# A change to a kernel

A Trainium2 kernel in Tile. Each change is traced through the code before it is run; then its result is given, and at the end why.

## The inputs

From the reference program:

~~~python
D_MODEL = 1024
BATCH = 1
SEQ = 512
DEPTH = 2
N_EVEN = (DEPTH + 1) // 2
N_ODD = DEPTH // 2
EPS = 1e-6
ROPE_THETA = 10000.0
BLOCK = 128
A_HEADS = 8
A_KV_HEADS = 2
A_GROUP = A_HEADS // A_KV_HEADS
A_HEAD_DIM = D_MODEL // 16
A_WINDOW = 128
A_WIDTH = A_HEADS * A_HEAD_DIM
A_KV_WIDTH = A_KV_HEADS * A_HEAD_DIM
B_WIDTH = D_MODEL // 2
POOL_WINDOWS = (2, 4, 8, 16)
B_GROUPS = len(POOL_WINDOWS)
B_GROUP_DIM = B_WIDTH // B_GROUPS
EVEN_IN = A_WIDTH + 2 * A_KV_WIDTH + B_WIDTH
C_HEADS = 8
C_NOPE = 64
C_ROPE = 32
C_VDIM = 64
C_Q_RANK = D_MODEL // 4
C_KV_RANK = D_MODEL // 8
C_WIDTH = C_HEADS * C_VDIM
D_WIDTH = D_MODEL // 2
D_BLOCKS = 8
D_BLOCK_DIM = D_WIDTH // D_BLOCKS
CONV_WIDTH = 4
LRU_C = 8.0
ODD_IN = C_Q_RANK + C_KV_RANK + C_ROPE + 2 * D_WIDTH
D_FF = 4 * D_MODEL
F32 = jnp.float32
DEPTH_2 = 1
PLE_DIM = 256
D_MIX = D_MODEL
HEAD_DIM = 64
RMS_EPS = 1e-6
CONV_W = D_MIX // 4
CONV_K = 3
NSA_HEADS = 6
NSA_KV_HEADS = 2
NSA_GROUP = NSA_HEADS // NSA_KV_HEADS
def setup_inputs(seed=0):
    out = dict(first_inputs(seed))
    for name, value in second_inputs(seed + 1).items():
        if name != "x":
            out[name + "_2"] = value
    return out
def setup_inputs(seed=0):
    import zlib
    import numpy as np
    out = dict(_drawn_inputs(seed))
    spreads = {}
    factors = {'e_norm_mix': 4.451,
     'e_sink': 8.0,
     'e_pool_scale': 4.474,
     'o_norm_mix': 3.407,
     'o_g_cq': 8.0,
     'o_g_ckv': 8.0,
     'o_conv_b': 10.306,
     'o_lru_ba': 64.0,
     'o_lru_bx': 64.0,
     'final_norm': 7.958,
     'conv_b_2': 28.294,
     'norm_mlp': 6.632,
     'norm_mix_2': 5.162,
     'cmp_pe_2': 23.27,
     'p_2': 8.0,
     'w_ple_gate_2': 8.0,
     'w_ple_proj_2': 8.0}
    for name, (base, spread) in spreads.items():
        noise = np.random.default_rng([zlib.crc32(name.encode()), seed]).standard_normal(out[name].shape)
        drawn = base * np.exp(spread * noise) if base else spread * noise
        out[name] = __import__('jax').numpy.asarray(drawn.astype(out[name].dtype))
    for name, factor in factors.items():
        out[name] = (out[name] * factor).astype(out[name].dtype)
    return out
~~~

## The kernel

This version passes the check below. Parts that the changes do not touch are left out, as marked.

~~~python
import math
from contextlib import ExitStack
import numpy as np
import concourse.bass as bass
import concourse.tile as tile
from concourse import mybir
from concourse._compat import with_exitstack
F32 = mybir.dt.float32
F32R = mybir.dt.float32r
BF16 = mybir.dt.bfloat16
AF = mybir.ActivationFunctionType
ALU = mybir.AluOpType
# ... lines 13 to 15 left out
T = 512
D = 1024
# ... lines 18 to 21 left out
_PRM = (
    ("e_norm", 8), ("o_norm", 8), ("n_mlp0", 8), ("n_mlp1", 8), ("n_fin", 8),
    ("n_mix2", 8), ("n_fin2", 8), ("pscale", 4), ("g_cq", 2), ("g_ckv", 1),
    ("cw", 16), ("cb", 4), ("ba", 8), ("bx", 8), ("lam", 8),
# ... lines 26 to 33 left out
_CST = (
    ("ident", 128), ("perm", 128), ("icnt", 64), ("v_cmp", 4),
    ("cos64", 512), ("sin64", 512), ("tqe", 512), ("tqo", 512), ("tk", 512),
# ... lines 37 to 47 left out
def _wadd(name, cols):
    _WT[name] = len(_WN)
    _WN.append((name, cols))
# ... lines 51 to 101 left out
def _layout(inp):
# ... lines 103 to 135 left out
    for d in range(2):
        for t, nm in enumerate(("o_lru_wa", "o_lru_wx")):
            for c in range(4):
                for s in range(2):
                    lru[64 * s:64 * s + 64, c * 4 + d * 2 + t, 64 * s:64 * s + 64] = \
                        f[nm][0, d, 2 * c + s]
    w["lru"] = lru.reshape(P, 2048)
    uq = f["o_w_uq"][0]
    for i in range(2):
        blocks = []
        for hd in range(4 * i, 4 * i + 4):
            nope, rp = ar(96 * hd, 96 * hd + 64), ar(96 * hd + 64, 96 * hd + 96)
            rot = np.roll(rp, -16)
            blocks.append(np.concatenate([rp, rot, nope] if hd % 2 else [nope, rp, rot]))
# ... lines 150 to 190 left out
    put("ba", _vec(f["o_lru_ba"][0]))
    put("bx", _vec(f["o_lru_bx"][0]))
# ... lines 193 to 201 left out
def _constants():
# ... lines 203 to 227 left out
    put("tk", np.concatenate([cs[:64], sn[:64]]))
    ic = np.zeros((4, 2, 8))
    for g, wd in enumerate((2, 4, 8, 16)):
        tt = np.arange(T)
        cnt = np.clip(tt + wd // 2, 0, T) - np.clip(tt - wd // 2, 0, T)
# ... lines 233 to 249 left out
_TUNE = {
    "a": dict(slack=2, gc=0.3, gt=-0.6, gw=-0.5, low=1, lat=0.1, wide=1, mm=4, sc=2, tr=5, av=2, ahead=3,
              streams=3, share=0.1),
    "b": dict(slack=0.5, gc=0.4, gt=0, gw=0, low=4, lat=0.15, wide=2, mm=4, sc=4, tr=4, av=2),
    "c": dict(slack=4, gc=0, gt=-0.4, gw=0.6, low=4, lat=0.1, wide=2, mm=4, sc=4, tr=3, av=2, ahead=7,
              streams=2, share=0, pf=2, rl=3),
    "d": dict(slack=0.5, gc=0.4, gt=0, gw=0, low=4, lat=0.15, wide=2, mm=4, sc=4, tr=4, av=2),
    "e": dict(slack=6, gc=0.4, gt=0, gw=0, low=10, lat=0.1, wide=2, mm=5, sc=2, tr=3, av=3, ahead=4,
              streams=1, share=0.1),
    "f": dict(slack=0.5, gc=0.3, gt=-1, gw=0, low=6, lat=0.1, wide=2, mm=4, sc=3, tr=4, av=3, ahead=6,
              streams=2, share=0, pf=1, rl=3),
}
class _Task:
    def __init__(self, gen, low):
        self.gen, self.low, self.due, self.done = gen, low, 0.0, False
class _Engine:
# ... lines 266 to 269 left out
    def cost(self, name, a, k):
# ... lines 271 to 274 left out
        if self.kind == "S":
            us = 0.06 + n / 1090.0 + (0.09 if "accum_out" in k else 0.0)
            fn = str(a[2]).split(".")[-1]
            tab = {"Exp": "e", "Tanh": "e", "Sigmoid": "s", "Sqrt": "q"}.get(fn)
# ... lines 279 to 303 left out
class _Flow:
# ... lines 305 to 312 left out
    def go(self, gen, low=False):
        t = _Task(gen, low)
        t.due = self.now + 0.1
        self.tasks.append(t)
        return t
    def chains(self):
        self.pump()
        for t in [t for t in self.tasks if not t.low] + [t for t in self.tasks if t.low]:
            if t.due <= self.now and not (t.low and max(e.free for e in self.engines) > self.now + self.low):
                self.last = 0.0
                try:
                    d = next(t.gen)
                    if d == "low":
                        t.low = True
# ... lines 327 to 386 left out
    live = list(gens)
# ... lines 388 to 402 left out
def tile_hybrid(ctx: ExitStack, tc: tile.TileContext, wt, xT, pT, prm_d, cst_d, out):
# ... lines 404 to 408 left out
    go = fl.go
    V, S, G = (_Engine(fl, e, k) for e, k in ((nc.vector, "V"), (nc.scalar, "S"), (nc.gpsimd, "G")))
    fl.engines = (V, S, G)
    cons = ctx.enter_context(tc.tile_pool(name="cons", bufs=1))
# ... lines 413 to 423 left out
    def blk(name="b", dt=F32, n=T):
        return bp.tile([P, TB], dt, tag="b", bufs=NB, name=uid(name))[:, 0:n]
    def small(n, name="s", dt=F32):
        return sp.tile([P, n], dt, tag=f"s{n}", bufs=24, name=uid(name))
    held = dict(mm=0, sc=0, tr=0, av=0)
# ... lines 429 to 435 left out
        return pp.tile([P, T], F32, tag="ps", bufs=8, name=uid(tag))
# ... lines 437 to 444 left out
    def give(tag):
        banks.append(max(fl.now, fl.last) + 0.1)
# ... lines 447 to 472 left out
    def copy(out, src, scale=None):
        n, ps = width(out), src.space == PSUM
        sc = 1.0 if scale is None else scale
        e = first((S, 0.06 + n / 1090.0), *(() if ps else ((G, 0.07 + n * 0.00117 + fl.gc),)))
        if e is S:
            S.activation(out, src, AF.Copy, scale=sc)
        else:
            G.tensor_scalar(out, src, sc, 1.0, op0=ALU.mult, op1=ALU.mult)
    def tt(op, out, a, b, bias=None):
        n = width(out)
        if PSUM in (a.space, b.space):
            e = V
        else:
            e = first((V, 0.07 + n / 960.0), (G, 0.07 + n * 0.00227 + (fl.gt if bias is None else bias)))
        e.tensor_tensor(out, a, b, op=op)
    NRAW, NSPLIT, AHEAD = 4, 4, 3
    units, order = {}, []
    class Unit:
# ... lines 491 to 499 left out
        def load(self):
# ... lines 501 to 507 left out
            self.at.append(wl["dma"] + 2.0)
# ... lines 509 to 538 left out
        def split(self):
# ... lines 540 to 546 left out
            for (c0, c1), t in zip(self.parts, self.at):
# ... lines 548 to 551 left out
                tt(ALU.subtract, self.lo[:, c0:c1], r[:, c0:c1], f(self.hi[:, c0:c1]), fl.gw)
# ... lines 553 to 565 left out
    def plan(*names):
        for nm in names:
            for i in range((_WN[_WT[nm]][1] + 1023) // 1024):
                order.append(unit(nm, i))
    ahead = []
    def keep_ahead(n, *names):
        us = iter([unit(nm, i) for nm in names for i in range((_WN[_WT[nm]][1] + 1023) // 1024)])
        def chain():
            for u in us:
                if u.task is None and u.raw is None:
                    ahead.append(u)
                    yield from u.keep()
        for _ in range(n):
            go(chain(), low=True)
    def pump():
# ... lines 581 to 593 left out
        for i, u in enumerate(order[:AHEAD]):
            if u.kept is not None:
                continue
            if u.task is None and wl["split"] + wl["due"] < NSPLIT and u.raw is not None and u.at[0] <= fl.now \
                    and (i == 0 or max(S.free, V.free) <= fl.now + fl.slack):
# ... lines 599 to 604 left out
        def at(self, c, n, keep=False):
# ... lines 606 to 624 left out
    for c in range(NC):
        x.append(blk("x"))
        (nc.scalar if c == 0 else nc.sync).dma_start(x[c], xT[:, c, :])
        wl["dma"] = max(wl["dma"], fl.now) + 0.73
        x_at.append(wl["dma"] + 2.0)
# ... lines 630 to 642 left out
    def PR(name, i=0, n=1):
        o, w = _PO[name]
        return prm[:, o + i:o + i + n]
# ... lines 646 to 651 left out
    def masks(*names):
        ts = [C(nm, 512) for nm in names]
        yield 18.0
        for nm, t in zip(names, ts):
            o = {"m_lo": 128, "m_d4": 640, "m_d16": 1152}[nm]
# ... lines 657 to 665 left out
        ps = pp.tile([P, T], F32, tag="ps", bufs=8, name="warm")
# ... lines 667 to 669 left out
    S.activation(nhalf[:, 0:1], onec, AF.Copy, scale=-0.5)
    def split_ps(ps, hi, lo, scale=None):
        copy(hi, ps, scale)
        yield
        if scale is None:
            tt(ALU.subtract, lo, ps, f(hi))
        else:
            V.scalar_tensor_tensor(lo, ps, scale, f(hi), op0=ALU.mult, op1=ALU.subtract)
    def split_to(act, ps, scale=None):
        act.hi, act.lo = blk("hi", F32R), blk("lo", F32R)
        yield from split_ps(ps, act.hi, act.lo, scale)
        yield
        act.done = True
    def mm3g(ps, w, b, nk, mv, m=P, bw=P, base=0, cs=slice(0, T), keep=False):
# ... lines 684 to 686 left out
    def mm3(ps, w, c, a, start, stop, m=P, bw=P, cs=slice(0, T), keep=False):
# ... lines 688 to 701 left out
    class SumSq:
# ... lines 703 to 705 left out
        def add(self, src, scale=None):
# ... lines 707 to 709 left out
            if scale is not None:
                S.activation(sq, src, AF.Square, scale=scale)
            elif src.space == PSUM or first((S, 0.53), (G, 1.23)) is S:
                S.activation(sq, src, AF.Square)
# ... lines 714 to 716 left out
            self.parts.append(sq)
            self.n -= 1
        def total(self):
            while self.n or len(self.parts) > 1:
# ... lines 721 to 724 left out
                tt(ALU.add, a, a, b)
                yield
                self.parts.append(a)
# ... lines 728 to 736 left out
    def rstd_c(r, ss, n):
        s = yield from ss.tok()
        v = small(4, "ms")
        V.tensor_scalar(v, s, 1.0 / n, EPS, op0=ALU.mult, op1=ALU.add)
# ... lines 741 to 747 left out
        ps = yield from takec("tr")
# ... lines 749 to 761 left out
    def v_stack(z):
        ps = yield from takec("tr")
# ... lines 764 to 767 left out
        for i in range(2):
# ... lines 769 to 771 left out
            r.append((v, src))
# ... lines 773 to 806 left out
    class Head:
        def __init__(self, passes, rng, masks, v, scale=1.0, nsink=None, sink=None, gate=None):
            self.passes, self.rng, self.masks, self.v = passes, rng, masks, v
            self.scale, self.nsink, self.sink, self.gate = scale, nsink, sink, gate
            self.done = False
            self.join = None
        def expo(self, qbs, ps):
            sc = self.scale
            for qb, o in qbs:
                n = self.pr[qb].shape[1]
                c = self.nm[:, qb:qb + 1]
# ... lines 818 to 824 left out
            for qb, o in qbs:
                n = self.pr[qb].shape[1]
                S.activation(self.pr[qb], ps[:, o:o + n], AF.Exp, bias=self.nm[:, qb:qb + 1], scale=sc,
# ... lines 828 to 830 left out
        def score(self):
            self.nm, self.den = small(4, "nm"), small(4, "den")
            self.pr = [None] * NQ
            tasks = []
            for bn in BINS[self.rng]:
# ... lines 836 to 838 left out
                for qb in bn:
                    k0, k1 = self.rng(qb)
                    self.pr[qb] = t[:, o:o + k1 - k0]
                    qbs.append((qb, o))
                    o += k1 - k0
                for i, (q, k) in enumerate(self.passes):
                    for qb, o in qbs:
                        k0, k1 = self.rng(qb)
                        mm(ps[:, o:o + k1 - k0], q[:, qb * P:(qb + 1) * P], k[:, k0:k1],
                           i == 0 and qb == bn[0], i == len(self.passes) - 1, r_us(k1 - k0))
                    if i == 0:
                        for where, m in self.masks.get(bn, ()):
                            mm(where(ps), identb, m, False, False, r_us(width(m)))
                tasks.append(go(self.expo(qbs, ps)))
                yield
            go(self.join(self, tasks) if self.join is not None else self.finish(tasks))
        def finish(self, tasks):
            yield from waitc(*tasks)
            if self.sink is not None:
                es = small(4, "es")
                S.activation(es, self.nm, AF.Exp, bias=self.sink, scale=1.0)
# ... lines 860 to 946 left out
    def at(i, n=1, step=1):
# ... lines 948 to 960 left out
    def residual(c, ps, then=None, prev=None):
# ... lines 962 to 965 left out
        tt(ALU.add, x[c], x[c], ps)
# ... lines 967 to 987 left out
    def next_norm(gcol, *sums):
        h = acts()
        def then(c):
            go(split_to(h[c], x[c], gcol(c)))
            for ss, sc in sums:
                go(ss.add(x[c], None if sc is None else sc(c)))
# ... lines 994 to 997 left out
    def start(c):
        while fl.now < x_at[c]:
            yield 0.1
        yield from split_to(h[c], x[c], PR("e_norm", c))
    def sums():
        for c in range(NC):
            yield from waitc(h[c])
            go(ss.add(x[c]))
# ... lines 1006 to 1011 left out
    def rope_tables():
        yield from waitc(rb)
        tt(ALU.mult, cosr, cosr, rb.t)
        tt(ALU.mult, sinr, sinr, rb.t)
# ... lines 1016 to 1020 left out
    def first_masks():
        yield from masks("m_lo")
        V.tensor_copy(mb[:, 0:128], ident)
        V.tensor_scalar(nsink, PR("sink", 0, 8), -1.0, None, op0=ALU.mult)
# ... lines 1025 to 1027 left out
    def rope64(ps, then):
        zs = blk("zs")
        S.activation(zs, ps, AF.Copy)
# ... lines 1031 to 1036 left out
        tt(ALU.mult, a, zs, cosr)
# ... lines 1038 to 1040 left out
        tt(ALU.add, a, a, b_)
# ... lines 1042 to 1052 left out
    def kv_blocks():
        w = weights("ein2")
        kps = yield from take("mm")
        ps = yield from take("mm")
# ... lines 1057 to 1061 left out
        def vchain(ps=ps):
# ... lines 1063 to 1067 left out
            v0.append((yield from v_stack(z)))
# ... lines 1069 to 1078 left out
    def pool_chain(g, ps, wpl):
# ... lines 1080 to 1089 left out
        while s < wd:
            nx = blk("us", n=TB)
            n -= s
            tt(ALU.add, nx[:, :n], cur[:, :n], cur[:, s:s + n])
# ... lines 1094 to 1108 left out
        def mul():
            ps2 = yield from take("mm")
            yield from mm3g(ps2, wpl, g, 1, [a])
            def evac():
                yield from split_to(yhl[g], ps2, PR("pscale", g))
                give("mm")
            go(evac())
        fill.insert(0, mul())
    fill = [q_blocks(), pooling(), out_proj("eout", yhl, 0)]
    yz = {}
    def store(hd, base, post=None):
        def done(po):
            i = hd // 2
            if i not in yz:
                yz[i] = [blk("ya"), 0]
            y = yz[i][0]
            yield from combine(po, y[64 * (hd % 2):64 * (hd % 2) + 64])
            yz[i][1] += 1
            if yz[i][1] == 2:
                del yz[i]
                if post is not None:
                    yield from post(i, y)
                yield from split_to(yhl[base + i], y)
        return done
    def job0(hd):
        st = {}
        def score():
            g = hd // 4
            q = qs[hd]
            st["h"] = Head([(q, ks[g][0]), (q, ks[g][1])], band3, band3_masks, lambda kb: v0[0](kb, g),
                           SC64, nsink=nsink[:, hd:hd + 1], sink=PR("sink", hd))
            return st["h"].score()
        return (lambda: hd in qs and 1 in ks and v0 and nmask.done, score,
                lambda: st["h"].apply(done=store(hd, 4)))
    fl.phase("a")
    fl.run(kv_blocks(), None)
    fl.run(attend([job0(i) for i in range(8)], fl.ahead, fl.streams), fill, fl.share)
    ss = SumSq(NC)
    h, then = next_norm(lambda c: PR("n_mlp0", c), (ss, None))
    fill.append(out_proj("eout", yhl, 1, then))
    plan(*[f"m0_{t}_{g}_{i}" for g in range(4) for t in (1, 2) for i in range(4)])
    plan("oin0", "oin1", "lru", "oin4", "oin5", "oin2", "oin3", "ukv0", "uq0", "ukv1", "uq1",
         *[f"oout{i}" for i in range(4)])
    fl.finish(fill)
    def mlp(l, h, rb, then):
        for g in range(4):
            us = acts()
            for i in range(4):
                w = weights(f"m{l}_1_{g}_{i}")
                for b in range(2):
                    ps = yield from take("mm")
                    yield from mm3g(ps, w, b, NC, h)
                    def act(ps=ps, u=us[2 * i + b]):
                        yield from waitc(rb)
                        a = blk("ma")
                        V.scalar_tensor_tensor(a, ps, 0.0, rb.t, op0=ALU.max, op1=ALU.mult)
                        give("mm")
                        yield
                        u.hi, u.lo = blk("uh", F32R), blk("ul", F32R)
                        S.activation(u.hi, a, AF.Square)
                        tt(ALU.mult, a, a, a)
                        yield
                        tt(ALU.subtract, u.lo, a, f(u.hi))
                        yield
                        u.done = True
                    go(act())
            for i in range(4):
                w = weights(f"m{l}_2_{g}_{i}")
                for b in range(2):
                    ps = yield from take("mm")
                    yield from mm3g(ps, w, b, NC, us)
                    go(residual(2 * i + b, ps, then if g == 3 else None))
    xs = [dp.tile([NC, P, T], F32, name=f"xs{i}") for i in range(2)]
    def reload(i):
        def one(c):
            x[c] = blk("x")
            nc.sync.dma_start(x[c], xs[i][c])
            x_at[c] = fl.now + fl.rl
        return one
    r_, rb = rms(ss)
    ss = SumSq(NC)
    h2, then1 = next_norm(lambda c: PR("o_norm", c), (ss, None))
    def then(c):
        nc.sync.dma_start(xs[0][c], x[c])
        yield from then1(c)
# ... lines 1194 to 1200 stand in the diff
        V.tensor_max(sp_e, sp_a, lam)
        yield
        S.activation(sp_e, sp_e, AF.Exp, scale=-1.0)
        yield
        V.tensor_scalar(sp_z, sp_e, 2.0, None, op0=ALU.add)
        yield
        V.reciprocal(sp_z, sp_z)
        yield
        V.tensor_mul(sp_z, sp_z, sp_e)
        yield
        V.tensor_mul(sp_y, sp_z, sp_z)
        V.memset(sp_s, 1.0 / 17.0)
        yield
        for k in (15, 13, 11, 9, 7, 5, 3, 1):
            V.tensor_mul(sp_s, sp_s, sp_y)
            yield
            V.tensor_scalar(sp_s, sp_s, 1.0 / k, None, op0=ALU.add)
            yield
        V.scalar_tensor_tensor(sp_s, sp_s, 2.0, sp_z, op0=ALU.mult, op1=ALU.mult)
        V.tensor_scalar(sp_a, sp_a, 0.0, None, op0=ALU.max)
        yield
        V.tensor_add(sp_s, sp_s, sp_a)
# ... lines 1223 to 1229 stand in the diff
    fl.phase("b")
    keep_ahead(2, "oin0", "oin1", "lru", "oin4", "oin5", "oin2", "oin3", "ukv0", "uq0", "ukv1", "uq1",
                  *[f"oout{i}" for i in range(4)])
    fl.run(mlp(0, h, rb, then))
    h = h2
    r_t, rb = rms(ss)
    SC96 = 96.0 ** -0.5
    class Latent:
        def __init__(self, n, wname, nb, gname, scale):
            self.nb, self.gname, self.w = nb, gname, weights(wname)
            self.a = acts(nb)
            self.ss = SumSq(nb)
            self.r, self.b = Later(), Later()
            go(self.scales(n, scale))
            go(bcast_c(self.b, self.r))
        def blocks(self):
            for b in range(self.nb):
                ps = yield from take("mm")
                yield from mm3g(ps, self.w, b, NC, h)
                def evac(ps=ps, b=b):
                    t = go(self.ss.add(ps))
                    yield from split_to(self.a[b], ps, PR(self.gname, b))
                    yield from waitc(t)
                    give("mm")
                go(evac())
        def scales(self, n, scale):
            s = yield from self.ss.tok()
            yield from waitc(r_t)
            t = small(4, "lt")
            V.tensor_mul(t, r_t.t, r_t.t)
            V.scalar_tensor_tensor(t, s, 1.0 / n, t, op0=ALU.mult, op1=ALU.mult)
            give("tr")
            V.tensor_scalar(t, t, EPS, None, op0=ALU.add)
            yield
            q = powm(t)
            yield
            V.scalar_tensor_tensor(q, q, scale, r_t.t, op0=ALU.mult, op1=ALU.mult)
            yield 0.2
            self.r.t = q
            self.r.done = True
    tq, tk = (C("tqe"), C("tqo")), C("tk")
    kr, tqr = Later(), Later()
    def latents():
        yield from ckv.blocks()
        ps = yield from take("mm")
        yield from mm3g(ps, ckv.w, 1, NC, h)
        def evac():
            yield from waitc(rb)
            V.tensor_mul(tk, tk, rb.t)
            V.tensor_mul(tk, ps, tk)
            give("mm")
            yield
            t = blk("kr")
            S.activation(t[0:64], tk[64:128], AF.Copy)
            yield
            V.tensor_add(t[0:64], tk[0:64], t[0:64])
            yield
            S.activation(t[64:128], t[0:64], AF.Copy)
            kr.t = t
            yield
            kr.done = True
            yield from waitc(cq.b)
            for i in range(2):
                tt(ALU.mult, tq[i], tq[i], cq.b.t)
            yield
            tqr.done = True
        go(evac())
    qt, kt, vt = {}, {}, {}
    def mla_proj(i):
        wq, wkv = weights(f"uq{i}"), weights(f"ukv{i}")
        def kevac(ps, b):
            yield from waitc(ckv.b, kr)
            zs = [blk("kz"), blk("kz")]
            for j, z in enumerate(zs):
                r, o = slice(64 * j, 64 * j + 64), slice(64 - 64 * j, 128 - 64 * j)
                copy(z[o], kr.t[o])
                V.tensor_mul(z[r], ps[r], ckv.b.t[r])
            give("mm")
            yield
            for j, z in enumerate(zs):
                a = _Act()
                yield from split_to(a, z)
                kt[2 * b + j] = a.hi, a.lo
        def qevac(ps, hd):
            yield from waitc(tqr)
            z = blk("qz")
            V.tensor_mul(z, ps, tq[hd % 2])
            give("mm")
            yield
            a = _Act()
            yield from split_to(a, z)
            qt[hd] = a.hi, a.lo
        def vevac(ps, b):
            yield from waitc(ckv.b)
            z = blk("vz")
            V.tensor_mul(z, ps, ckv.b.t)
            give("mm")
            yield
            vt[b] = yield from v_stack(z)
        for b in range(2):
            ps = yield from take("mm")
            yield from mm3g(ps, wkv, b, 1, ckv.a)
            go(kevac(ps, 2 * i + b))
            for j in range(2):
                ps = yield from take("mm")
                yield from mm3g(ps, wq, 2 * b + j, 2, cq.a)
                go(qevac(ps, 4 * i + 2 * b + j))
            ps = yield from take("mm")
            yield from mm3g(ps, wkv, 2 + b, 1, ckv.a)
            go(vevac(ps, 2 * i + b))
    xcs, gelu = [Later() for _ in range(4)], [Later() for _ in range(4)]
    def xr_blocks(i):
        w = weights(f"oin{i}")
        for b in range(2):
            ps = yield from take("mm")
            yield from mm3g(ps, w, b, NC, h)
            def evac(ps=ps, c=2 * i + b):
                yield from waitc(rb)
                xp = blk("xp", n=TB)
                G.memset(xp[:, 0:2], 0.0)
                G.memset(xp[:, T + 2:T + 3], 0.0)
                V.tensor_mul(xp[:, 2:T + 2], ps, rb.t)
                give("mm")
                yield
                xc = blk("xc")
                S.activation(xc, xp[:, 0:T], AF.Identity, bias=PR("cb", c), scale=PR("cw", c))
                yield
                for j in range(1, 4):
                    V.scalar_tensor_tensor(xc, xp[:, j:j + T], PR("cw", 4 * j + c), xc,
                                           op0=ALU.mult, op1=ALU.add)
                yield
                a = _Act()
                yield from split_to(a, xc)
                xcs[c].t = (xc, a)
                xcs[c].done = True
            go(evac())
    def xg_blocks(i):
        w = weights(f"oin{2 + i}")
        for b in range(2):
            ps = yield from take("mm")
            yield from mm3g(ps, w, b, NC, h)
            def evac(ps=ps, c=2 * i + b):
                yield from waitc(rb)
                z, t = blk("gz"), blk("gt")
                V.tensor_mul(z, ps, rb.t)
                give("mm")
                yield "low"
                S.activation(t, z, AF.Square, scale=math.sqrt(0.044715))
                yield
                V.scalar_tensor_tensor(t, t, 1.0, z, op0=ALU.add, op1=ALU.mult)
                yield
                S.activation(t, t, AF.Tanh, scale=math.sqrt(2.0 / math.pi))
                yield
                V.scalar_tensor_tensor(z, t, 1.0, z, op0=ALU.add, op1=ALU.mult)
                yield
                gelu[c].t = z
                gelu[c].done = True
            go(evac())
    def lru():
        wlru = weights("lru")
        gates, ts = {}, []
        for c in range(4):
            yield from wait(xcs[c])
            for d in range(2):
                for t, bn in ((0, "ba"), (1, "bx")):
                    ps = yield from take("mm")
                    yield from mm3g(ps, wlru, c * 4 + d * 2 + t, 1, [xcs[c].t[1]])
                    def evac(ps=ps, k=(c, d, t), b=PR(bn, 4 * d + c)):
                        gates[k] = blk("sg")
                        S.activation(gates[k], ps, AF.Sigmoid, bias=b)
                        give("mm")
                        yield
                    ts.append(go(evac()))
        go(lru_chain(gates, ts), low=True)
    def lru_chain(gates, ts):
        yield from waitc(*ts)
        la = {}
        keys = [(c, d) for c in range(4) for d in range(2)]
        def decay(c, d):
            r = gates[c, d, 0]
            la[c, d], th = blk("la"), blk("lt")
            a = la[c, d]
            S.activation(a, r, AF.Exp, scale=nsp8[:, 4 * d + c:4 * d + c + 1])
            S.activation(th, r, AF.Tanh, scale=sp8[:, 4 * d + c:4 * d + c + 1])
# ... lines 1414 to 1420 stand in the diff
        tk = []
        for k in keys:
            tk.append(go(decay(*k), low=True))
            yield
        yield from waitc(*tk)
        for k in keys:
            S.activation(gates[k + (0,)], gates[k + (0,)], AF.Sqrt)
        yield
        def state(c):
            hs = []
            for d in range(2):
                b, ig, a = gates[c, d, 0], gates[c, d, 1], la[c, d]
                tt(ALU.mult, b, b, ig)
                if d == 0:
                    V.tensor_tensor_scan(ig, a, b, 0.0, ALU.mult, ALU.add)
                else:
                    V.tensor_tensor_scan(ig[:, ::-1], a[:, ::-1], b[:, ::-1], 0.0, ALU.mult, ALU.add)
                hs.append(ig)
                yield
            tt(ALU.add, hs[0], hs[0], hs[1])
            yield
            yield from waitc(gelu[c])
            y = blk("ly")
            V.scalar_tensor_tensor(y, hs[0], 0.5, gelu[c].t, op0=ALU.mult, op1=ALU.mult)
            yield
            yield from split_to(yhl[c], y)
        for c in range(4):
            go(state(c), low=True)
            yield
    def job1(hd):
        st = {}
        def score():
            (qh, ql), (kh, kl) = qt[hd], kt[hd]
            st["h"] = Head([(qh, kh), (ql, kh), (qh, kl)], full, {},
                           lambda kb: vt[hd // 2](kb, hd % 2))
            return st["h"].score()
        return (lambda: hd in qt and hd in kt and hd // 2 in vt, score,
                lambda: st["h"].apply(done=store(hd, 4)))
    yhl = acts()
    cq = Latent(256, "oin4", 2, "g_cq", SC96)
    ckv = Latent(128, "oin5", 1, "g_ckv", 1.0)
    fl.phase("c")
    fl.run(_chain(xr_blocks(0), xr_blocks(1), lru(), cq.blocks(), latents(), xg_blocks(0), xg_blocks(1)))
    fill.extend([mla_proj(1), out_proj("oout", yhl, 0, first=reload(0))])
    fl.run(mla_proj(0), fill, 0.0)
    fl.run(attend([job1(i) for i in range(8)], fl.ahead, fl.streams), fill, fl.share)
    ss = SumSq(NC)
    h, then = next_norm(lambda c: PR("n_mlp1", c), (ss, None))
    fill.append(out_proj("oout", yhl, 1, then))
    plan(*[f"m1_{t}_{g}_{i}" for g in range(4) for t in (1, 2) for i in range(4)])
    plan(*[f"tin{i}" for i in range(16)], "tout0", "tout1", "proj", "tout2", "tout3",
         *[f"gate{i}" for i in range(4)])
    fl.finish(fill)
    g12 = cons.tile([P, 8], F32, name="g12")
    V.tensor_mul(g12, PR("n_fin", 0, 8), PR("n_mix2", 0, 8))
    r_, rb = rms(ss)
    sa, sb = SumSq(NC), SumSq(NC)
    h2, then = next_norm(lambda c: g12[:, c:c + 1], (sa, None), (sb, lambda c: PR("n_fin", c)))
    fl.phase("d")
    keep_ahead(3, *[f"tin{i}" for i in range(16)], *[f"tout{i}" for i in range(4)], "proj",
               *[f"gate{i}" for i in range(4)])
    fl.run(mlp(1, h, rb, then))
    h = h2
    r1, r1b, r2, rb = Later(), Later(), Later(), Later()
    go(rstd_c(r1, sa, D))
    def second_norm():
        s = yield from sb.tok()
        yield from waitc(r1)
        t4 = small(4, "t4")
        V.tensor_mul(t4, r1.t, r1.t)
        V.scalar_tensor_tensor(t4, s, 1.0 / D, t4, op0=ALU.mult, op1=ALU.mult)
        give("tr")
        V.tensor_scalar(t4, t4, EPS, None, op0=ALU.add)
        yield
        q = powm(t4)
        yield
        V.tensor_mul(q, q, r1.t)
        yield 0.2
        r2.t = q
        r2.done = True
    go(second_norm())
    go(bcast_c(rb, r2))
    go(bcast_c(r1b, r1))
    def spill():
        yield from waitc(r1b)
        for c in range(NC):
            t = blk("xr")
            V.scalar_tensor_tensor(t, x[c], PR("n_fin", c), r1b.t, op0=ALU.mult, op1=ALU.mult)
            nc.sync.dma_start(xs[1][c], t)
            yield
    go(spill())
    t_at = {nm: i for i, (nm, _) in enumerate(_T_BLOCKS)}
    def block(name):
        i = t_at[name]
        ps = yield from take("mm")
        yield from mm3g(ps, weights(f"tin{i // 2}"), i % 2, NC, h)
        return ps
    def zevac(ps, scale=None):
        yield from waitc(rb)
        z = blk("z")
        if scale is None:
            V.tensor_mul(z, ps, rb.t)
        else:
            V.scalar_tensor_tensor(z, ps, scale, rb.t, op0=ALU.mult, op1=ALU.mult)
        give("mm")
        yield
        return z
    env = {"nq": {}, "dq": {}, "dk": {}, "dv": {}, "ks": {}, "kw": {}}
    def evac_to(ps, then, scale=None):
        def chain():
            z = yield from zevac(ps, scale)
# ... lines 1532 to 1547 left out
    def gate_weights():
# ... lines 1549 to 1557 left out
        tt(ALU.subtract, w[:, :, 32:64], raw, f(w[:, :, 0:32]))
# ... lines 1559 to 1562 left out
    def gates():
        yield from wait(wgate)
        ps = yield from take("mm")
# ... lines 1566 to 1569 left out
        def chain():
# ... lines 1571 to 1579 left out
            S.activation(gt.rearrange("p j b -> p b j"), pt[:, 0:72].rearrange("p (b j) -> p b j", j=18), AF.Sigmoid)
# ... lines 1581 to 1584 left out
    def nsa_first():
        for nm, then in (("ks", lambda z: k_stacks(z, env["ks"])), ("vs", set_v("vs")),
                         ("kw", lambda z: k_stacks(z, env["kw"])), ("vw", set_v("vw"))):
            ps = yield from block(nm)
            evac_to(ps, then)
        yield from gates()
        yield from nsa_q(0)
        for nm in ("kc", "vc"):
            ps = yield from block(nm)
            evac_to(ps, set_z(nm))
    def nsa_q(i):
        ps = yield from block(f"nq{i}")
        evac_to(ps, lambda z: q_stacks(z, env["nq"], 2 * i), SC64)
    def compress():
        w2 = blk("w2", n=256)
        nc.sync.dma_start(w2, wt[_WT["cmp2"], :, 0:256])
        pe = PR("pe", 0, 64).rearrange("p (k a c) -> p k a c", k=2, a=2)
        hid = []
        for kv, nm in ((0, "kc"), (1, "vc")):
            w1 = []
            for i in range(2):
                w1.append(blk("w1"))
                c = 1024 * kv + 512 * i
                nc.sync.dma_start(w1[i], wt[_WT["cmp1"], :, c:c + 512])
            while nm not in env:
                yield
            src = env[nm]
            hs = blk("hs")
            ps = yield from take("tr")
            fgs = []
            def unfold():
                for half in range(2):
                    fg = blk("ft")[:, 0:496].rearrange("p (c g n) -> p c g n", c=8, g=2)
                    fgs.append(fg)
# ... lines 1619 to 1634 left out
            def act(ps=ps, hs=hs):
                S.activation(hs[0:64, 0:62], ps[0:64, 0:62], AF.Sigmoid)
                yield
                V.tensor_mul(hs[0:64, 0:62], hs[0:64, 0:62], ps[0:64, 0:62])
                give("tr")
                yield
            hid.append((hs, go(act())))
# ... lines 1642 to 1644 left out
        ps = yield from take("tr")
        ps2 = yield from take("tr")
        for g in range(2):
            hg = slice(31 * g, 31 * g + 31)
# ... lines 1649 to 1651 left out
        def parts():
# ... lines 1653 to 1656 left out
            S.activation(vcm[0:31, :, 0, :], vv, AF.Copy)
            S.activation(kch, kz3, AF.Copy)
# ... lines 1659 to 1668 left out
    def silus():
        ts = []
        zs = {}
        for n in zn:
# ... lines 1673 to 1676 left out
            ts.append(evac_to(ps, keep))
        yield from wait(*ts)
        def sig():
            ss_ = {}
            for n in zn:
                ss_[n] = blk("sz")
                S.activation(ss_[n], zs[n], AF.Sigmoid)
            for n in zn:
                yield
                tt(ALU.mult, ss_[n], ss_[n], zs[n])
# ... lines 1687 to 1689 left out
    def conv(c):
        ps = yield from block(f"ac{c}")
        evac_to(ps, set_z(f"ac{c}"))
        ps = yield from block(f"ah{c}")
        evac_to(ps, set_z(f"ah{c}"))
        ps = yield from block(f"ab{c}")
        evac_to(ps, set_z(f"ab{c}"))
        def chain():
# ... lines 1698 to 1701 left out
            tt(ALU.mult, xp[:, 2:T + 2], env[f"ac{c}"], env[f"ah{c}"])
            tt(ALU.mult, env[f"ab{c}"], env[f"ab{c}"], env[f"az{c}"])
            yield
            y = blk("cv")
            S.activation(y, xp[:, 0:T], AF.Identity, bias=PR("cb2", c), scale=PR("cw2", c))
            yield
            for j in (1, 2):
                V.scalar_tensor_tensor(y, xp[:, j:j + T], PR("cw2", 2 * j + c), y,
                                       op0=ALU.mult, op1=ALU.add)
            tt(ALU.mult, y, y, env[f"ab{c}"])
# ... lines 1712 to 1727 left out
    def cmp_probs(g):
        ps = yield from take("sc")
# ... lines 1730 to 1740 left out
        def chain():
# ... lines 1742 to 1748 left out
            S.activation(p3, p3, AF.Exp)
# ... lines 1750 to 1757 left out
            tt(ALU.mult, p3, p3, dn.unsqueeze(2).to_broadcast([P, 12, 32]))
# ... lines 1759 to 1761 left out
    def nsa_jobs(hd):
# ... lines 1763 to 1791 left out
        def gate_z(i, y):
            while f"nz{i}" not in env:
                yield 0.2
            tt(ALU.mult, y, y, env[f"nz{i}"])
# ... lines 1796 to 1801 left out
    def dil_jobs(hh):
        heads = [None] * 3
        tasks, joined = [], []
        def join(hd_, ts):
            tasks.extend(ts)
            joined.append(hd_)
# ... lines 1808 to 1810 left out
        def weights3():
            yield from waitc(*tasks)
            mn, tot = small(4, "mn"), small(4, "tot")
            V.tensor_tensor(mn, heads[0].nm, heads[1].nm, op=ALU.min)
            V.tensor_tensor(mn, mn, heads[2].nm, op=ALU.min)
            e = [small(4, "eg") for _ in range(3)]
            for g in range(3):
                V.tensor_sub(e[g], mn, heads[g].nm)
            yield
            for g in range(3):
                S.activation(e[g], e[g], AF.Exp)
# ... lines 1822 to 1835 left out
        def job(g):
# ... lines 1837 to 1843 left out
            def done(po):
# ... lines 1845 to 1849 left out
                if yd[g][1] == 2:
                    tt(ALU.mult, y, y, env[f"dz{g}"])
# ... lines 1852 to 1857 left out
    def ple_proj():
# ... lines 1859 to 1864 left out
        for b in range(8):
            ps = yield from take("mm")
            yield from mm3g(ps, wj, b, 2, pl)
            def evac(ps=ps, b=b):
                pj[b].t = blk("pj")
                copy(pj[b].t, ps)
                give("mm")
                yield
                pj[b].done = True
            go(evac())
# ... lines 1875 to 1878 left out
    def gate_blocks():
        for i in range(3):
            w = weights(f"gate{i}")
            for b in range(2):
# ... lines 1883 to 1885 left out
                def evac(ps=ps, c=c):
                    s = blk("sg")
                    S.activation(s, ps, AF.Sigmoid)
                    give("mm")
                    yield
                    yield from waitc(pj[c])
                    tt(ALU.mult, s, s, pj[c].t)
                    tt(ALU.add, x[c], x[c], s)
                    yield
                    yield from sf.add(x[c])
                    z = blk("xg")
                    copy(z, x[c], PR("n_fin2", c))
                    yield
                    for t in range(2):
                        xg[NC * t + c].t = z
                        xg[NC * t + c].done = True
                go(evac())
        w = weights("gate3")
        last = [blk("xg"), blk("xg")]
        for t in range(2):
            cs = slice(256 * t, 256 * t + 256)
            sq, r = [Later(), Later()], Later()
            tasks.append(go(last_rstd(cs, sq, r)))
            for j in range(2):
                for b in range(2):
                    if t == 0 or j == 0:
                        tasks.append(go(outputs(t, b, j, r, ("sc", "av")[t])))
            if t == 1:
                for b in range(2):
                    tasks.append(go(outputs(t, b, 1, r, "mm")))
# ... lines 1916 to 1920 left out
    def last_evac(ps, c, cs, sq, z, zl):
        s = blk("sg")[:, 0:256]
        S.activation(s, ps[:, 0:256], AF.Sigmoid)
# ... lines 1924 to 1930 left out
        S.activation(sq.t, x[c][:, cs], AF.Square)
        V.tensor_scalar(z[:, cs], x[c][:, cs], PR("n_fin2", c), None, op0=ALU.mult)
# ... lines 1933 to 1936 left out
    def last_rstd(cs, sq, r):
# ... lines 1938 to 1941 left out
        ps = yield from takec("tr")
# ... lines 1943 to 1949 left out
        V.tensor_scalar(v[:, 0:2], ps[:, 0:2], 1.0 / D, EPS, op0=ALU.mult, op1=ALU.add)
# ... lines 1951 to 1956 left out
    def outputs(t, b, j, r, tag):
        yield from waitc(dense)
        ps = yield from takec(tag)
# ... lines 1960 to 1966 left out
        if first((S, 0.53), (V, 0.6)) is S:
            S.activation(o, ps, AF.Copy, scale=r.t[:, b:b + 1])
# ... lines 1969 to 1986 left out
    fill.append(out_proj("tout", yhl, 1, then))
# ... lines 1988 to 1990 left out
    while not all(t.done for t in tasks):
        fl.idle()
_INS = ("wt", "xT", "pT", "prm", "cst")
def kernel(**inputs):
# ... lines 1995 to 2000 left out
    for name in _INS:
        a = np.ascontiguousarray(lay[name])
        arrays[f"in_{name}_dram"] = a
        args.append(nc.dram_tensor(f"in_{name}_dram", a.shape, mybir.dt.from_np(a.dtype),
                                   kind="ExternalInput").ap())
    args.append(nc.dram_tensor("out_0_dram", (T, D), F32, kind="ExternalOutput").ap())
# ... lines 2007 to 2010 left out
~~~

## The check

Each version is built for the chip and then run in the instruction-level simulator with its race detector on. The run must end, and the outputs must be finite and agree with the reference within bounds. A version can fail by a data race, a semaphore race, a deadlock, NaN or inf, wrong values, a read of memory that it has not written, or a refusal by the build. The simulator fills memory that was never written with NaN and refuses most reads of bytes that still belong to an earlier tile. Tile gives a tile its slot at its first write; tiles of one tag take their slots in the order in which the code first writes them, while other ready work may be reordered; a deadlock over slots is found when the kernel is built.

## Change 1, to the kernel above

~~~diff
--- before.py
+++ after.py
@@ -1194,7 +1194,7 @@
     lam = PR("lam", 0, 8)
     s1 = lambda nm: cons.tile([P, 8], F32, name=nm)
     sp_a, sp_e, sp_z, sp_y, sp_s = (s1(f"sp{i}") for i in range(5))
-    sp8, nsp8, nsp16 = s1("sp8"), s1("nsp8"), s1("nsp16")
+    sp8, nsp8 = s1("sp8"), s1("nsp8")
     def softplus():
         V.tensor_scalar(sp_a, lam, -1.0, None, op0=ALU.mult)
         yield
@@ -1223,7 +1223,6 @@
         yield
         V.tensor_scalar(sp8, sp_s, 8.0, None, op0=ALU.mult)
         V.tensor_scalar(nsp8, sp_s, -8.0, None, op0=ALU.mult)
-        V.tensor_scalar(nsp16, sp_s, -16.0, None, op0=ALU.mult)
         yield
     go(softplus())
     go(masks("m_d4", "m_d16"))
@@ -1414,7 +1413,7 @@
             yield
             tt(ALU.mult, gates[c, d, 1], gates[c, d, 1], xcs[c].t[0])
             yield
-            S.activation(r, r, AF.Exp, scale=nsp16[:, 4 * d + c:4 * d + c + 1])
+            V.tensor_mul(r, a, a)
             yield
             V.scalar_tensor_tensor(r, r, 1.0, th, op0=ALU.add, op1=ALU.mult)
             yield
~~~

### Trace

1. The diff, hunk by hunk.
- Hunk 1 drops the `cons` tile `nsp16` ([128, 8] fp32, 32 bytes per partition); `sp8` and `nsp8` stay.
- Hunk 2 drops the VectorE write of `nsp16` in `softplus`; the `yield` after it stays.
- Hunk 3 replaces the ScalarE `Exp` of `r` with scale `nsp16` by `V.tensor_mul(r, a, a)`. It touches `r = gates[c, d, 0]` and `a = la[c, d]`, both tag "b" blocks of [128, 512] fp32. No PSUM bank and no hand-written semaphore is involved.

2. Is `nsp16` still named somewhere? Its definition sits at line 1197. The printed uses are the definition, the write and the read in `decay`, and the diff removes all three. The lines left out after 1197 belong to the second network (from line 1532) and to `kernel`; they are not printed. Within the printed lines no reference survives, and the pool only shrinks.

3. What waits go with the removed write? It read `sp_s` and wrote `nsp16` on VectorE, after `V.tensor_scalar(nsp8, sp_s, -8.0, ...)`. Its only consumer was the removed `Exp`. `decay` still reads `nsp8` and `sp8`, whose writes remain. `go(softplus())` starts before `fl.run(mlp(0, ...))`, and `lru` runs in phase "c", so those writes are traced first and Tile draws the read-after-write edges from them.

4. Who writes `a` before the new read? `la[c, d], th = blk("la"), blk("lt")`, `a = la[c, d]`, then `S.activation(a, r, AF.Exp, scale=nsp8[:, 4 * d + c:4 * d + c + 1])` writes all 512 columns on 128 partitions. This stands in the same generator, two `yield`s ahead of the new line. Trips: (c, d) = (0, 0) uses column 0, (0, 1) column 4, (2, 1) column 6, (3, 1) column 7, all inside the 8 columns. Each trip has its own `a`, `th` and `r`.

5. Is the value the same? With s = `sp_s` (the softplus of -lam, so s > 0) and r the sigmoid gate in [0, 1], a = exp(-8 s r). The old line gave exp(-16 s r); the new one gives a·a = exp(-16 s r). The next line forms (r + 1)·th = (1 + a²)·tanh(8 s r). Since tanh(u) = (1 - e^(-2u)) / (1 + e^(-2u)) with u = 8 s r, the product is 1 - a², as before. `a` itself is not overwritten, so the scan in `state` still gets the decay.

6. Can the later `Sqrt` see a negative or NaN input? a lies in [0, 1], so 1 + a² lies in [1, 2], and th ≥ 0 as its argument is non-negative. Saturated gates give r = 0 (a = 1, th = 0, result 0) or r = 1 (even an underflow of a² to 0 would give th). Both ends are finite.

7. Does accuracy suffer? The Trainium skill, "ScalarE: Activation LUTs", gives a measured `exp` error of up to 165 ULP, about 2e-5 relative. Squaring doubles that to about 4e-5, and adding 1 does not enlarge it. The small factor still comes from `Tanh`, so no cancellation enters.

8. Can the new write of `r` overtake its readers? Before, ScalarE read `r` for `Exp` and `Tanh` and overwrote it on the same engine. Now VectorE overwrites it: a write after read across engines. The read of `a` orders it after the `Exp` only; the `Tanh` read of `r` needs its own edge. `S.activation(th, r, AF.Tanh, ...)` is traced before `V.tensor_mul(r, a, a)` on the same tile, outside any critical section, so Tile's access history records the edge and emits the wait. The following `V.scalar_tensor_tensor(r, r, 1.0, th, ...)` reads `r` from the same engine and `th` from ScalarE; both are traced dependencies too.

9. Is the operand legal, and are its neighbours safe? All three operands are fp32 SBUF slices starting at partition 0. The Trainium skill, "VectorE: DVE Perf Modes", ties the hang and the NCC_IBIR297 refusal to two SBUF inputs starting in different places; here both inputs are `a`, one start. The output is a different tile, so nothing overlaps.

10. Can slots deadlock? The new line allocates nothing, and `a` lives on until `state`, so no lifetime grows. The modelled clock does shift: eight ScalarE ops of about 0.53 each move to VectorE, so `first` choices and the interleaving of `blk` writes can change downstream. Data handoffs there are guarded by `waitc(*tk)`, `waitc(gelu[c])` and `.done` flags, not by time. `NB` and the bodies of `take` and `fl.run` are left out, so peak tag "b" use cannot be counted.

11. Weighing. No printed line shows a certain fault. The riskiest new access is the VectorE write of `r` against the ScalarE `Tanh` read, closed by that `S.activation(th, r, AF.Tanh, ...)` being traced first on the same tile. A slot deadlock from the shifted schedule remains a small possibility. The forecast is a pass.

Verdict before the run: it passes the check (chance of passing: 90 in 100).

### Result

The version passed the check.

## Why change 1 passed

A near version deadlocked:

~~~text
DeadlockException: Deadlock detected!
Tile sp4_1745 (needed by I-2029, InstTensorScalarPtr from kernel.py::302) is waiting for a slot of tag 'sp4' (without tag= or offset=, a tile's tag is its name) of pool 'cons' (bufs=1); all of that tag's slots are held by sp4_1744.
If the tiles on a line above must be live at the same time, raise bufs= for their tag or give some of them another tag.
  line 2008, in kernel: with _tile.TileContext(nc) as tc:
~~~

From that version to this one (the hunks that bear on the fault; 2 others are left out):

~~~diff
--- before.py
+++ after.py
@@ -1195,5 +1195,5 @@
     s1 = lambda nm: cons.tile([P, 8], F32, name=nm)
     sp_a, sp_e, sp_z, sp_y, sp_s = (s1(f"sp{i}") for i in range(5))
-    sp4, nsp4, nsp8, hba, hbx = (s1(nm) for nm in ("sp4", "nsp4", "nsp8", "hba", "hbx"))
+    sp8, nsp8 = s1("sp8"), s1("nsp8")
     def softplus():
         V.tensor_scalar(sp_a, lam, -1.0, None, op0=ALU.mult)
@@ -1222,9 +1222,6 @@
         V.tensor_add(sp_s, sp_s, sp_a)
         yield
-        V.tensor_scalar(sp4, sp_s, 4.0, None, op0=ALU.mult)
-        V.tensor_scalar(nsp4, sp_s, -4.0, None, op0=ALU.mult)
+        V.tensor_scalar(sp8, sp_s, 8.0, None, op0=ALU.mult)
         V.tensor_scalar(nsp8, sp_s, -8.0, None, op0=ALU.mult)
-        V.tensor_scalar(hba, PR("ba", 0, 8), 0.5, None, op0=ALU.mult)
-        V.tensor_scalar(hbx, PR("bx", 0, 8), 0.5, None, op0=ALU.mult)
         yield
     go(softplus())
~~~

The change removes a tile and moves one operation across engines. The place most exposed was `V.tensor_mul(r, a, a)`: VectorE now overwrites `r` while ScalarE may still read it. `S.activation(th, r, AF.Tanh, ...)` is traced earlier on the same tile, so Tile orders the write after that read. The value holds because a·a = exp(-16 s r).

The near version's fault lies in the allocation line that this change also edits; the message reports it at the tile's first write. By the message, a tile without `tag=` or `offset=` takes its name as its tag. Pool `cons` has `bufs=1`, so each name has one slot. `s1(f"sp{i}") for i in range(5)` names five tiles `sp0` to `sp4`, and the fifth is `sp_s`. The near version added another tile named `"sp4"`. The holder `sp4_1744` is likely `sp_s`, and `sp4_1745` the new tile. `V.tensor_scalar(sp4, sp_s, 4.0, None, op0=ALU.mult)` must read the holder while writing the waiter, so the slot cannot be released first, and the build reported the deadlock.

The `range(5)` line stands in the passing version too. What protects it is `sp8, nsp8 = s1("sp8"), s1("nsp8")`: neither name falls in `sp0` to `sp4`, so each keeps its own slot. On the chip: not run.

The trace in hindsight. Steps 5 and 8 decided it: the identity (1 + a²)·tanh(8 s r) = 1 - a², and the traced `Tanh` read ahead of the VectorE write. Step 2 rested on left-out lines for the absence of another `nsp16` use; the build and run settle that. Step 10 rested on the left-out `NB`, `take` and `fl.run`; the pass settles the slot doubt for this schedule. Step 7's error figures were measured on the chip, where this version was not run. The trace did not compare tile names in `cons`; the change added none, so no clash could arise.

To carry over. When the line that allocates SBUF tiles without `tag=`, `offset=` or a `bufs=` of their own from a `bufs=1` pool is edited, expand generated names such as `f"sp{i}"` and compare them with the literal ones: equal names share one slot, and an instruction that reads one while writing the other deadlocks at build.
